# A change to a kernel

A Trainium2 kernel in Tile. Each change is traced through the code before it is run; then its result is given, and at the end why.

## The inputs

From the reference program:

~~~python
D_MODEL = 1024
BATCH = 1
SEQ = 512
DEPTH = 2
N_A_LAYERS = DEPTH // 2
N_B_LAYERS = DEPTH - N_A_LAYERS
HEAD_DIM = 64
MIX_WIDTH = D_MODEL
MEM_HEADS = 4
MEM_WIDTH = MEM_HEADS * HEAD_DIM
MAIN_WIDTH = MIX_WIDTH - MEM_WIDTH
CHUNK = 128
A_GROUPS = 6
A_GROUP_DIM = MAIN_WIDTH // A_GROUPS
FOX_HEADS = MAIN_WIDTH // HEAD_DIM
Q_BLOCK = 128
N_MEM = 256
D_FF = -(-8 * D_MODEL // (3 * 256)) * 256
RMS_EPS = 1e-6
LN_EPS = 1e-5
FORGET_BIAS = 4.0
kernel_name = "yoco_gmlp_fox_memory_hybrid"
_drawn_inputs = setup_inputs
def setup_inputs(seed: int = 0) -> dict:
    key = jax.random.key(seed)
    ks = jax.random.split(key, 24)
    f32 = jnp.float32
    def dense(k, shape, fan_in):
        return jax.random.normal(k, shape, f32) * (fan_in ** -0.5)
    def gain(k, shape):
        return 1.0 + 0.05 * jax.random.normal(k, shape, f32)
    x = jax.random.normal(ks[0], (BATCH, SEQ, D_MODEL), f32)
    mem = jax.random.normal(ks[1], (BATCH, N_MEM, D_MODEL), f32)
    w_shared_kv = jnp.concatenate([
        dense(ks[19], (D_MODEL, 2 * MAIN_WIDTH), D_MODEL),
        0.1 * dense(ks[20], (D_MODEL, FOX_HEADS), D_MODEL)], axis=-1)
    return {
        'x': x,
        'mem': mem,
        'ln_mix_pre': gain(ks[2], (DEPTH, D_MODEL)),
        'ln_mix_post': gain(ks[3], (DEPTH, D_MODEL)),
        'ln_ffn_pre': gain(ks[4], (DEPTH, D_MODEL)),
        'ln_ffn_post': gain(ks[5], (DEPTH, D_MODEL)),
        'ln_mem': gain(ks[6], (DEPTH, D_MODEL)),
        'w_mem_kv': dense(ks[7], (DEPTH, D_MODEL, 2 * MEM_WIDTH), D_MODEL),
        'w_out': dense(ks[8], (DEPTH, MIX_WIDTH, D_MODEL), MIX_WIDTH),
        'w_ffn_gate': dense(ks[9], (DEPTH, D_MODEL, D_FF), D_MODEL),
        'w_ffn_up': dense(ks[10], (DEPTH, D_MODEL, D_FF), D_MODEL),
        'w_ffn_down': dense(ks[11], (DEPTH, D_FF, D_MODEL), D_FF),
        'w_in_a': dense(ks[12], (N_A_LAYERS, D_MODEL, 2 * MAIN_WIDTH + MEM_WIDTH), D_MODEL),
        'w_spatial': dense(ks[13], (N_A_LAYERS, A_GROUPS, CHUNK, CHUNK), CHUNK),
        'b_spatial': 1.0 + 0.05 * jax.random.normal(ks[14], (N_A_LAYERS, A_GROUPS, CHUNK), f32),
        'ln_v_g': gain(ks[15], (N_A_LAYERS, MAIN_WIDTH)),
        'ln_v_b': 0.02 * jax.random.normal(ks[16], (N_A_LAYERS, MAIN_WIDTH), f32),
        'ln_shared': gain(ks[17], (D_MODEL,)),
        'w_shared_kv': w_shared_kv,
        'b_forget': FORGET_BIAS + 0.1 * jax.random.normal(ks[18], (FOX_HEADS,), f32),
        'w_in_b': dense(ks[21], (N_B_LAYERS, D_MODEL, MAIN_WIDTH + MEM_WIDTH), D_MODEL),
    }
def setup_inputs(seed=0):
    import zlib
    import numpy as np
    out = dict(_drawn_inputs(seed))
    spreads = {}
    factors = {'ln_mem': 5.18,
     'ln_v_b': 5.969,
     'b_forget': 28.472,
     'b_spatial': 2.788,
     'ln_v_g': 4.021,
     'ln_shared': 8.0}
    for name, (base, spread) in spreads.items():
        noise = np.random.default_rng([zlib.crc32(name.encode()), seed]).standard_normal(out[name].shape)
        drawn = base * np.exp(spread * noise) if base else spread * noise
        out[name] = jnp.asarray(drawn.astype(out[name].dtype))
    for name, factor in factors.items():
        out[name] = (out[name] * factor).astype(out[name].dtype)
    return out
~~~

## The kernel

This version passes the check below. Parts that the changes do not touch are left out, as marked.

~~~python
from contextlib import ExitStack, contextmanager
import concourse.bass as bass
import concourse.tile as tile
from concourse import mybir
from concourse._compat import with_exitstack
F32 = mybir.dt.float32
F32R = mybir.dt.float32r
BF16 = mybir.dt.bfloat16
AF = mybir.ActivationFunctionType
ALU = mybir.AluOpType
AX = mybir.AxisListType
PSUM = bass.MemoryType.PSUM
P = 128
T = 512
D = 1024
KT = 8
TB = T // P
NMEM = 256
MAIN = 768
NG = 6
HID = 22
HEADS = 12
MH = 4
RMS_EPS = 1e-6
LN_EPS = 1e-5
NEG = -1.0e30
WIDE = 256 + HEADS
G_MIX_PRE, G_MIX_POST, G_FFN_PRE, G_FFN_POST, G_MEM, G_SHARED = 0, 2, 4, 6, 8, 10
HALVES = ((0, 256), (256, 512))
FULL = (0, 512)
RA, R0, RB, R1, U0 = (0.6,0.4,0.25,0.45,6)
ORDER = (6, 7, 0, 1, 2, 3, 4, 5)
@with_exitstack
def hybrid(ctx: ExitStack, tc: tile.TileContext, i: dict, out: bass.AP):
    nc = tc.nc
    cp = ctx.enter_context(tc.tile_pool(name="const", bufs=1))
    ap = ctx.enter_context(tc.tile_pool(name="acts", bufs=36))
    yp = ctx.enter_context(tc.tile_pool(name="plain", bufs=12))
    tp = ctx.enter_context(tc.tile_pool(name="temps", bufs=4))
    wp = ctx.enter_context(tc.tile_pool(name="weights", bufs=4))
    sp = ctx.enter_context(tc.tile_pool(name="small", bufs=8))
    pp = ctx.enter_context(tc.tile_pool(name="psum", bufs=3, space=PSUM))
    dp = ctx.enter_context(tc.tile_pool(name="scratch", bufs=1, space=bass.MemoryType.DRAM))
    n_of = {}
    last_load, last_exp, last_split, last_hi, last_turn = [None], [None], [None], [None], [None]
    def name(s):
        n_of[s] = n_of.get(s, 0) + 1
        return f"{s}_{n_of[s]}"
    def act(s, dt=F32R, shape=(P, T)):
        return ap.tile(list(shape), dt, tag="a", name=name(s))
    def plain(s, shape=(P, T), dt=F32):
        return yp.tile(list(shape), dt, tag="y", name=name(s))
    def prob(s, shape=(P, T)):
        return tp.tile(list(shape), F32, tag="p", name=name(s), bufs=6)
    def temp(s, shape=(P, T), tag="t", bufs=4, dt=F32):
        return tp.tile(list(shape), dt, tag=tag, name=name(s), bufs=bufs)
    def small(s, n=4, dt=F32):
        return sp.tile([P, n], dt, tag=f"s{n}", name=name(s))
    def ps(tag, shape=(P, T), s="ps"):
        return pp.tile(list(shape), F32, tag=tag, name=name(s), bufs=2 if tag == "tr" else 3)
    V, A, PE, G = nc.vector, nc.scalar, nc.tensor, nc.gpsimd
    idle = temp("idle", dt=BF16)
    V.memset(idle, 0.0)
    o = ps("tr", s="idle")
    for _ in range(11):
        PE.matmul(o, idle[:, :P], idle, start=True, stop=True)
    gains = cp.tile([P, 11 * 8 + 8], F32, name="gains")
    nc.scalar.dma_start(gains, i["gains"])
    def gain(block, k):
        c = block * KT + k
        return gains[:, c : c + 1]
    ident = cp.tile([P, P], F32, name="ident")
# ... lines 73 to 76 left out
    tri = cp.tile([P, T], F32R, name="tri")
    G.affine_select(out=tri, in_=tmp, pattern=[[1, T]], compare_op=ALU.is_ge,
                    fill=0.0, base=0, channel_multiplier=-1)
    ident_b = cp.tile([P, P], BF16, name="ident_b")
# ... lines 81 to 85 left out
    neg = cp.tile([P, P], BF16, name="neg")
    V.tensor_copy(neg, neg_f[:, :P])
    avg = cp.tile([P, 1], F32, name="avg")
    V.memset(avg, 1.0 / D)
    mhalf = cp.tile([P, 4], F32, name="mhalf")
    V.memset(mhalf, -0.5)
    rms_eps = cp.tile([P, 1], F32, name="rms_eps")
    V.memset(rms_eps, RMS_EPS)
    early = cp.tile([P, 1], F32, name="early")
    A.activation(early, avg, AF.Copy, scale=2.0)
    def pair_of_parts(n=512, aside=False):
        if aside:
            return act("whi"), act("wlo")
        return tuple(wp.tile([P, 2 * WIDE], F32R, tag=t, name=name("w" + t), bufs=8)[:, :n] for t in ("hi", "lo"))
    def cut(pair, w):
        return [(pair[0][:, d : d + w], pair[1][:, d : d + w]) for d in range(0, pair[0].shape[1], w)]
    def raw_tile():
        return wp.tile([P, 1024], F32, tag="raw", name=name("raw"), bufs=4)
    def load(dst, src):
        last_load[0] = nc.sync.dma_start(dst, src)
        credit[1] += credit[0]
        while credit[1] >= 1:
            credit[1] -= 1
            sums_ahead()
    def loaded(src):
        raw = raw_tile()
        load(raw, src)
        return raw
    two_sums, to_sum, credit = {}, [], [0, 0]
    def order_of_sums(layer):
        gates = lambda m: [("w_gate", layer, m)]
        ups = lambda m: [("w_up", layer, m)]
        downs = lambda k: [("w_down", layer, k), ("w_down", layer, k + 2)]
        for k0 in range(2, 22, 4):
            to_sum.extend(gates(k0) + (downs(k0 - 4) if k0 > 2 else []) + ups(k0) + gates(k0 + 2) + ups(k0 + 2))
    def sums_ahead():
        if to_sum:
            w, layer, m = to_sum.pop(0)
            both = two_sums[w, layer, m] = dp.tile([P, 1040], F32, tag=name("sums"), name=name("sums"))[:, :1024]
# ... lines 125 to 135 left out
    def sums_of(*key):
        while key not in two_sums:
            sums_ahead()
        return two_sums[key]
    def prepared(src, shape, eng=None):
        raw = wp.tile([P, 1024], F32, tag="raw", name=name("raw"), bufs=4)
        n = shape[0] * shape[1]
        dst = raw[:, :n].rearrange("p (a b) -> p a b", a=src.shape[1]) if len(src.shape) == 3 else raw[:, :n]
        load(dst, src)
        return weight_parts(raw, shape, eng)
    def weight_parts(raw, shape, eng=None):
        n = shape[0] * shape[1]
        parts = []
        for d in range(0, n, 512):
            pair = pair_of_parts(min(512, n - d))
            split(raw[:, d : min(d + 512, n)], *pair, eng)
            parts += cut(pair, shape[1])
        return parts
    def moving_pair(src, aside=False):
        raw = wp.tile([P, 1024], F32, tag="raw", name=name("raw"), bufs=4)
        load(raw.rearrange("p (m c) -> p m c", m=4), src)
        four = raw.rearrange("p (m k c) -> p m k c", m=4, k=2)
        parts = []
        for x in range(2):
            hi, lo = (t.rearrange("p (m c) -> p m c", m=4) for t in pair_of_parts(aside=aside))
            split(four[:, :, x, :], hi, lo)
            parts.append((hi, lo))
        return parts
    def out_weights(layer, kp, dh, aside=False):
        return moving_pair(i["w_out"][layer, 4 * dh : 4 * dh + 4, :, 256 * kp : 256 * kp + 256]
                           .rearrange("m p c -> p m c"), aside)
    def down_weights(layer, k, dh, aside=False):
        return moving_pair(i["w_down"][layer, 4 * dh : 4 * dh + 4, :, k : k + 2, :]
                           .rearrange("m p k c -> p m (k c)"), aside)
    def token_products(o, x, w, tb, start, stop):
        c = slice(tb * P, (tb + 1) * P)
        mm3(o.rearrange("p (m c) -> p m c", c=P), (x[0][:, c], x[1][:, c]), w, start, stop)
    def mm3(o, w, x, start, stop, more=False):
        PE.matmul(o, w[0], x[0], start=start, stop=False, skip_group_check=more)
        PE.matmul(o, w[0], x[1], start=False, stop=False, skip_group_check=more)
        return PE.matmul(o, w[1], x[0], start=False, stop=stop, skip_group_check=more)
# ... lines 177 to 179 left out
        def step(b, k):
            return mm3(outs[b], ws[b][k], (xs[k][0][:, c0:c1], xs[k][1][:, c0:c1]), k == 0, k == nk - 1)
# ... lines 182 to 191 left out
    def queue(blocks):
        fs, loads = [], {}
        for load, some in blocks:
            loads.setdefault(max(len(fs) - 3, 0), []).append(load)
            fs += some
        def run(n):
            for f in (*loads.get(n, ()), fs[n]):
                f()
        return [lambda n=n: run(n) for n in range(len(fs))]
    def take(pieces, n):
        some = pieces[:n]
        del pieces[:n]
        return some
    @contextmanager
    def behind(*some):
        with ExitStack() as stack:
            for x in some:
                stack.enter_context(tc.issue_after(x.ins))
            yield
    def later(src_dst):
        with tc.issue_after(last_load[0].ins):
            for dst, src in src_dst:
                nc.sync.dma_start(dst, src)
    def split(src, hi, lo, eng=None):
        last_hi[0] = A.copy(hi, src)
        last_split[0] = last_hi[0], (eng or V).tensor_sub(lo, src, hi)
    def scaled_parts(src, g, hi, lo):
        last_hi[0] = A.activation(hi, src, AF.Copy, scale=g)
        V.scalar_tensor_tensor(out=lo, in0=src, scalar=g, in1=hi, op0=ALU.mult, op1=ALU.subtract)
    def broadcast(r4, tbs, o, c0):
        for tb in tbs:
            PE.transpose(o[:, tb * P - c0 : (tb + 1) * P - c0], r4[:, tb : tb + 1].to_broadcast([P, P]), ident)
    def rsqrt(dst, src, n):
        G.tensor_tensor(out=dst, in0=src, in1=mhalf[:, :n], op=ALU.pow)
    class Norm:
        def __init__(self, width=T):
            self.r4 = small("r4")
            self.acc, self.width = None, width
        def add(self, src):
            if self.acc is None:
                self.acc = temp("acc", tag="acc", bufs=2)
                A.activation(self.acc, src, AF.Square)
            else:
                sq = temp("sq")
                A.activation(sq, src, AF.Square)
                V.tensor_add(self.acc, self.acc, sq)
        def finish(self, cols):
            c0, c1 = cols
            tbs = range(c0 // P, c1 // P)
            t0, t1 = c0 // P, c1 // P
            st = ps("tr", (P, 4), s="st")
            for tb in tbs:
                some = self.sums(tb, cols)
                for n, sq in enumerate(some):
                    PE.matmul(st[:, tb : tb + 1], sq, avg, start=n == 0, stop=n == len(some) - 1)
            v = small("var")
            V.tensor_scalar_add(v[:, t0:t1], st[:, t0:t1], RMS_EPS)
            rsqrt(self.r4[:, t0:t1], v[:, t0:t1], t1 - t0)
        def sums(self, tb, cols):
            return [self.acc[:, c + tb * P : c + (tb + 1) * P] for c in range(0, T, self.width)]
        def spread(self, cols, dst=None):
            c0, c1 = cols
            rb = ps("tr", (P, c1 - c0), s="rb")
            broadcast(self.r4, range(c0 // P, c1 // P), rb, c0)
            if dst is None:
                return rb
            V.tensor_copy(dst[:, c0:c1], rb)
    class PairNorm(Norm):
        def __init__(self):
            self.r4 = small("r4")
            self.sq = {}
        def pair(self, j, cols):
            c0, c1 = cols
            self.sq[j, cols] = prob("sq", (P, 2, 256))
            A.activation(self.sq[j, cols], h[:, 2 * j : 2 * j + 2, c0:c1], AF.Square)
            if j:
                V.tensor_add(self.sq[0, cols], self.sq[0, cols], self.sq[j, cols])
            if j == KT // 2 - 1:
                one, two = (self.sq[0, cols][:, x, :] for x in range(2))
                V.tensor_add(one, one, two)
        def sums(self, tb, cols):
            return [self.sq[0, cols][:, 0, tb * P - cols[0] : (tb + 1) * P - cols[0]]]
    h = cp.tile([P, KT, T], F32, name="h")
    rbc = cp.tile([P, T], F32, name="rbc")
    def normed_parts(block, k, cols, hi, lo):
        c0, c1 = cols
        scaled_parts(h[:, k, c0:c1], gain(block, k), hi[:, c0:c1], lo[:, c0:c1])
    def parts(s):
        return [(act(f"{s}hi"), act(f"{s}lo")) for _ in range(KT)]
    mem_kv = []
    rmem = cp.tile([P, NMEM], F32, name="rmem")
    r4m = cp.tile([P, 2], F32, name="r4m")
    def load_mem():
        tiles = [plain("mem", (P, 2, NMEM)) for _ in range(KT // 2)]
        for k2, t in enumerate(tiles):
            nc.sync.dma_start(t, i["mem"][:, 2 * k2 : 2 * k2 + 2, :])
        return tiles
    def mem_sums(memt):
        norm = Norm(NMEM)
        for t in memt:
            norm.add(t.rearrange("p a b -> p (a b)"))
        return norm
    def rows(j):
        return slice(64 * j, 64 * j + 64), slice(64 - 64 * j, 128 - 64 * j)
    def stacked(f, cols, q, eng=None):
        c0, c1 = cols
        for j in range(2):
            own, other = rows(j)
            A.copy(q[j][own, c0:c1], f[own, c0:c1])
            (eng or V).tensor_sub(q[j][other, c0:c1], f[own, c0:c1], q[j][own, c0:c1])
    def mem_key_weights(layer):
        return [prepared(i["w_mem_k"][layer, m], (KT, P)) for m in range(2)]
    def mem_inputs(layer, memt):
        xs = []
        for k in range(KT):
            t = act("mparts", shape=(P, 2, NMEM))
            scaled_parts(memt[k // 2][:, k % 2, :], gain(G_MEM + layer, k), t[:, 0, :], t[:, 1, :])
            xs.append((t[:, 0, :], t[:, 1, :]))
        return xs
    def mem_project(layer, xs, wk):
        keys = []
        wv = [prepared(i["w_mem_v"][layer, kh], (4, 256)) for kh in range(2)]
        for m in range(2):
# ... lines 315 to 317 left out
            for j in range(2):
                own, other = rows(j)
                both = act("memk", shape=(P, 2, NMEM))
                A.copy(both[own, 0, :], kf[own, :])
                V.tensor_sub(both[own, 1, :], kf[own, :], both[own, 0, :])
                if layer:
                    G.dma_start(both[other, :, :].bitcast(F32), both[own, :, :].bitcast(F32))
                else:
                    A.copy(both[other, 0, :], kf[own, :])
                    V.tensor_sub(both[other, 1, :], kf[own, :], both[own, 0, :])
                keys.append(both)
# ... lines 329 to 340 left out
    def store(src, mixed, m):
        mixed[m] = act("mixedhi"), act("mixedlo")
        split(src, *mixed[m])
    joined = {}
    def join(o, mixed, m, j):
        own, _ = rows(j)
        if j == 0:
            mixed[m] = act("mixedhi"), act("mixedlo")
            f = joined[m] = temp("f", tag="acc", bufs=2)
        else:
            f = temp("f")
        A.copy(f[:64, :], o[64:, :])
        V.tensor_add(joined[m][own, :], o[:64, :], f[:64, :])
        if j:
            return lambda: split(joined[m], *mixed[m])
    class Softmax:
        def __init__(self):
            self.nmx, self.sm = small("nmx"), small("sm")
            self.p, self.tr = {}, {}
        def weigh(self, tb, lg, p):
            c = slice(tb, tb + 1)
            V.reduce_max(out=self.nmx[:, c], in_=lg, axis=AX.X, negate=True)
            last_exp[0] = A.activation(p, lg, AF.Exp, bias=self.nmx[:, c], accum_out=self.sm[:, c])
            self.p[tb] = p
        def norm(self, tb):
            if tb % 2:
                return
            V.reciprocal(self.sm[:, tb : tb + 2], self.sm[:, tb : tb + 2])
            for x in (tb + 1, tb):
                V.tensor_scalar_mul(self.p[x], self.p[x], self.sm[:, x : x + 1])
        def turn(self, n, pieces):
            tr = ps("tr", s="tr")
            hi, lo = temp("pT", dt=F32R), temp("pT", dt=F32R)
            for at, src in enumerate(pieces):
                PE.transpose(tr[:, at * P : (at + 1) * P], src, ident)
            w = len(pieces) * P
            split(tr[:, :w], hi[:, :w], lo[:, :w])
            last_turn[0] = last_hi[0]
            self.tr[n] = hi, lo
    class MemHead(Softmax):
        def __init__(self, layer, pr, j, q, dst):
            super().__init__()
            self.kv, self.pr, self.j, self.q, self.dst = mem_kv[layer], pr, j, q[pr], dst
            self.blocks = (0, 1)
        def logits(self, tb):
            if tb % 2:
                self.two = prob("mp", (P, 2, NMEM))
            lg = ps("lg", (P, NMEM), s="mlg")
            c = slice(tb * P, (tb + 1) * P)
            q, k = self.q[self.j], self.kv[0][2 * self.pr + self.j]
            PE.matmul(lg, q[:, c], k[:, 0, :], start=True, stop=False)
            PE.matmul(lg, q[:, c], k[:, 1, :], start=False, stop=True)
            self.weigh(tb, lg, self.two[:, tb % 2, :])
        def transpose(self, b):
            self.turn(b, [self.p[tb][:, b * P : (b + 1) * P] for tb in range(TB)])
        def values(self, b):
            if b == 0:
                self.o = ps("lg", s="mo")
            v = self.kv[1][b][:, 2 * self.pr + self.j, :, :].rearrange("p a b -> p (a b)")
            for n, part in enumerate(self.tr[b]):
                PE.matmul(self.o, v, part, start=(b, n) == (0, 0), stop=(b, n) == (1, 1))
            if b == 1:
                return join(self.o, self.dst, 6 + self.pr, self.j)
    class FoxHead(Softmax):
        TURNS = ((0,), (1, 3), (2,))
        def __init__(self, pr, j, vals, dst):
            super().__init__()
            self.pr, self.j, self.vals, self.dst = pr, j, vals, dst
            self.blocks = (0, 1, 2)
        def logits(self, tb):
# ... lines 411 to 413 left out
            lg = ps("lg", s="lg")
            PE.matmul(lg[:, :n], qa[:, c], ka[:, :n], start=True, stop=False)
            PE.matmul(lg[:, :n], qc[:68, c], kc[:68, :n], start=False, stop=False)
            PE.matmul(lg[:, c], ident_b, neg, start=False, stop=True)
            if tb:
                self.room = prob("p")
            if tb == 2:
                self.beside = self.room
            at = 384 if tb == 0 else 0
            self.weigh(tb, lg[:, :n], (self.beside if tb == 0 else self.room)[:, at : at + n])
        def transpose(self, b):
            self.turn(b, [self.p[tb][:, sb * P : (sb + 1) * P] for sb in self.TURNS[b] for tb in range(sb, TB)])
        def values(self, b):
# ... lines 427 to 429 left out
            for sb in self.TURNS[b]:
                n = T - sb * P
                v = self.vals[:, sb, self.j, :, :].rearrange("p a b -> p (a b)")
                for x, part in enumerate(self.tr[b]):
                    PE.matmul(self.o[:, sb * P :], v, part[:, at : at + n],
                              start=(sb, x) == (0, 0), stop=(sb, x) == (2, 1))
# ... lines 436 to 438 left out
    def attend(heads, before={}, between={}):
        steps = ("T0", "S3", "F0", "T1", "S2", "N3", "F1", "V0", "S1", "N2", "T2", "F2", "S0", "N1", "V1", "N0",
                 "F3", "V2", "F4")
        r, late = None, []
        for n, u in enumerate(list(heads) + [None]):
            more = list(between.get(n, ()))
# ... lines 445 to 447 left out
            for what in steps:
                x = int(what[1])
                if what[0] == "F":
                    for f in late + ahead[:1] + more[done : due[x]]:
                        f()
                    late, ahead = [], ahead[1:]
                    done = due[x]
                elif what[0] in "SN":
                    if u:
                        (u.logits if what[0] == "S" else u.norm)(x)
                elif r and x in r.blocks:
                    rest = (r.transpose if what[0] == "T" else r.values)(x)
                    if rest:
                        late.append(rest)
            assert not ahead
            r = u
        for f in late:
            f()
    def mem_heads(layer, q, mixed):
        heads = [MemHead(layer, pr, j, q, mixed) for pr in range(2) for j in range(2)]
        return heads
    def layer_a():
# ... lines 470 to 472 left out
        raws = [wp.tile([P, 1024], F32, tag="raw", name=name("raw"), bufs=4) for _ in range(4)]
        def some_weights(raw, src, half, parts, w):
            c = slice(512 * half, 512 * half + 512)
            last_load[0] = nc.sync.dma_start(raw[:, c], src[:, c])
            pair = pair_of_parts()
            split(raw[:, c], *pair)
            parts.extend(cut(pair, w))
        def query_weights(m, half):
            some_weights(raws[m], i["w_a_q"][m], half, wq[m], P)
        def first_value_weights(n):
            some_weights(raws[2 + n // 2], i["w_a_v"][0, n // 2], n % 2, w0, 256)
        def tokens(k):
            nc.sync.dma_start(h[:, k, :], i["x"][:, k, :])
            normed_parts(G_MIX_PRE, k, FULL, *a[k])
        def first_values(k):
            for tk in range(TB):
                c = slice(tk * P, (tk + 1) * P)
                mm3(first_sums[tk // 2][:, tk % 2, :], (a[k][0][:, c], a[k][1][:, c]), w0[k],
                    k == 0 and tk % 2 == 0, k == KT - 1, True)
        def queries(m, k):
            mm3(outs[m], wq[m][k], a[k], k == 0, k == KT - 1)
# ... lines 494 to 523 left out
            def load():
                for kh in range(2):
                    w.extend(prepared(i["w_a_v"][j, kh], (4, 256)))
            def piece(tk, kh):
                if kh == 0:
                    o.append(ps("mm", (P, 256), s="v"))
                c = slice(tk * P, (tk + 1) * P)
                for k in range(4 * kh, 4 * kh + 4):
                    mm3(o[tk], (a[k][0][:, c], a[k][1][:, c]), w[k], k == 0, k == KT - 1)
                if kh:
                    if tk % 2 == 0:
                        vg[j, tk // 2] = plain("vg", (P, 2, 256))
                    A.activation(vg[j, tk // 2][:, tk % 2, :], o[tk], AF.Copy, scale=pre.r4[:, tk : tk + 1])
            return load, [lambda tk=tk, kh=kh: piece(tk, kh) for tk in range(TB) for kh in range(2)]
        with tc.tile_pool(name="sgu", bufs=1) as lp:
            bsp = lp.tile([P, NG, P], F32, name="bsp")
# ... lines 540 to 572 left out
            vrows = lp.tile([2 * NG, P], F32, name="vrows")
            vcols = lp.tile([P, 2 * NG], F32, name="vcols")
# ... lines 575 to 577 left out
            wsf = wp.tile([P, 1024], F32, tag="raw", name="wsf", bufs=4)
# ... lines 579 to 585 left out
            def spatial_parts():
                for g in range(0, NG, 2):
                    both = wp.tile([P, 2 * WIDE], F32R, tag="hi" if g else "lo", name=name("whi"), bufs=8)[:, :512] \
                        .rearrange("p (a b c) -> p a b c", a=2, b=2)
                    split(wsf[:, g * P : (g + 2) * P].rearrange("p (a c) -> p a c", a=2), both[:, :, 0, :], both[:, :, 1, :])
                    ws.extend(both[:, n] for n in range(2))
            def spatial_bias():
                o = ps("tr", (P, 2 * NG), s="vcols")
                PE.transpose(o, vrows, ident[: 2 * NG, : 2 * NG])
                V.tensor_copy(vcols, o)
# ... lines 596 to 607 left out
            mv = lp.tile([P, TB, 2], F32, name="mv")
# ... lines 609 to 611 left out
            def gate_weights(n):
                while len(wu) < min(n, NG):
                    wu.append(prepared(i["w_a_u"][len(wu)], (KT, P)))
            def gate_piece(k):
                if k == 0:
                    gate_weights(1)
                    gate.append(ps("mm"))
                mm3(gate[0], wu[0][k], a[k], k == 0, k == KT - 1)
            def gate_inputs(m):
                gate_weights(m + 2)
                [o] = group([wu[m]], a, FULL, ["lg"]) if m else gate
                us.append(plain("u"))
                V.tensor_mul(us[m], o, rbc)
                A.activation(us[m], us[m], AF.Gelu_apprx_tanh)
# ... lines 626 to 633 left out
            def stats():
                for tk in range(TB):
                    st = sp.tile([P, 3, 6], F32, tag="bn", name=name("bn"))
                    for j in range(3):
                        V.bn_stats(out=st[:, j, :], in_=vg[j, tk // 2][:, tk % 2, :])
                    V.bn_aggr(out=mv[:, tk, :], in_=st)
                V.tensor_scalar_add(rv, mv[:, :, 1], LN_EPS)
                rsqrt(rv, rv, 4)
                V.scalar_tensor_tensor(out=nb, in0=mv[:, :, 0], scalar=-1.0, in1=rv, op0=ALU.mult, op1=ALU.mult)
# ... lines 643 to 656 left out
            def spatial(g):
                t = temp("s", (P, TB, P))
                c = slice((g % 2) * P, (g % 2 + 1) * P)
                for tp2 in range(2):
                    o = ps("mm", (P, 2, 2, P), s="s")
                    hi, lo = vp[g // 2, tp2]
                    for n in range(2):
                        PE.matmul(o[:, n], hi[:, n, c], ws[g], start=True, stop=False)
                        PE.matmul(o[:, n, 1, :], lo[:, n, c], ws[g][:, 0, :], start=False, stop=True)
                    two = t[:, 2 * tp2 : 2 * tp2 + 2, :]
                    V.scalar_tensor_tensor(out=two, in0=o[:, :, 0, :], scalar=vcols[:, g : g + 1],
# ... lines 668 to 693 left out
    def tail_of(xs, load, ys, eps=None, last=False, turned_sign=False):
# ... lines 695 to 697 left out
        def tail(tb, halfway=None, ahead=None):
            if not ws:
                for dh in range(2):
                    for kp in range(nk // 2):
# ... lines 702 to 708 left out
            for n, (dh, m0, m1) in enumerate(at):
# ... lines 710 to 722 left out
                if n == len(at) - 1:
                    V.scalar_tensor_tensor(out=v[:, c], in0=one, scalar=run, in1=eps[:, c] if eps is not None else rms_eps,
                                           op0=ALU.add, op1=ALU.add)
                elif n:
# ... lines 727 to 744 left out
    def turned(ys, k, tbs, out):
        for n, tb in enumerate(tbs):
            PE.transpose(out[:, n * P : (n + 1) * P], ys[tb][k // 4][:, k % 4 * P : (k % 4 + 1) * P], ident)
    def residual(o, k, cols, post):
        c0, c1 = cols
        V.scalar_tensor_tensor(out=h[:, k, c0:c1], in0=o, scalar=gain(post, k), in1=h[:, k, c0:c1],
                               op0=ALU.mult, op1=ALU.add)
    def out_part(layer, mixed):
        ys = [[None] * 2 for _ in range(TB)]
        def block(dh):
            w, o = [], []
            def load():
                for kp in range(2):
                    w.extend(out_weights(layer, kp, dh))
            def piece(tb, n):
                if n == 0:
                    o.append(ps("mm", s="y"))
                for k in range(2 * n, 2 * n + 2):
                    token_products(o[tb], mixed[ORDER[k]], w[k], tb, k == 0, k == 3)
                if n == 1:
                    ys[tb][dh] = plain("y")
                    A.copy(ys[tb][dh], o[tb])
            return load, [lambda tb=tb, n=n: piece(tb, n) for tb in range(TB) for n in range(2)]
        return ys, [block(dh) for dh in range(2)]
    def mix_tail(layer, mixed, ys):
        return tail_of([mixed[k] for k in ORDER[4:]], lambda kp, dh, aside: out_weights(layer, 2 + kp, dh, aside), ys)
    def boundary(phase, post, pre, nnorm, dst, block, evac, scaled=None):
        tail, ys, tail_split = phase
        h0, h1 = HALVES
        xs = {} if scaled is not None else parts("xs")
        def turn(half, pairs):
            cols = HALVES[half]
            c0, c1 = cols
            for j in pairs:
                tr = ps("tr", s="yt")
                for x in range(2):
                    turned(ys, 2 * j + x, (2 * half, 2 * half + 1), tr[:, 256 * x : 256 * x + 256])
                for x in range(2):
                    residual(tr[:, 256 * x : 256 * x + 256], 2 * j + x, cols, post)
                    if scaled is None:
                        normed_parts(pre, 2 * j + x, cols, *xs[2 * j + x])
                if scaled is not None:
                    scaled[j, half] = plain("hs", (P, 2, 256))
                    for x in range(2):
# ... lines 789 to 793 left out
        def inputs(half):
            if scaled is not None:
                return [tuple(t[:, k % 2, :] for t in xs[k // 2, half]) for k in range(KT)]
            c0, c1 = HALVES[half]
            return [tuple(t[:, c0:c1] for t in xs[k]) for k in range(KT)]
        for tb in range(3):
            tail(tb)
        turn(0, range(2))
        tail(3, lambda: turn(0, (2,)), lambda: turn(0, (3,)))
        with behind(*tail_split[0]):
            ws = [block(n) for n in range(4)]
        outs = group(ws, inputs(0), h0, ["mm", "lg"] * 2, lag=4,
                     after={3: lambda: turn(1, range(2)), 5: lambda: turn(1, range(2, 4))})
        nnorm.finish(h0)
        def evacuate(outs=outs):
            nnorm.spread(h0, dst)
            evac(outs, h0)
        outs = group(ws[:2], inputs(1), h0, ["mm", "lg"], after={1: evacuate})
        nnorm.finish(h1)
        outs += group(ws[2:], inputs(1), h0, ["mm", "lg"])
        def close():
            nnorm.spread(h1, dst)
            evac(outs, h1)
        return xs, close
    def pair_parts(s, src, room=None):
        hi, lo = room or [act(f"{s}{n}", shape=(P, 2, 256)) for n in ("hi", "lo")]
        split(src, hi, lo)
        return hi, lo
    def combined(xs, scaled, xp):
        t3, d2, t4 = [], [], []
        for j in range(2):
            b11, b12, b21, b22 = (scaled[x] for x in ((j, 0), (j, 1), (j + 2, 0), (j + 2, 1)))
            V.tensor_sub(b11, b11, b12)
            V.tensor_sub(b12, b22, b12)
            t3.append(pair_parts("t3", b12))
            V.scalar_tensor_tensor(out=b22, in0=b11, scalar=-1.0, in1=b22, op0=ALU.mult, op1=ALU.subtract)
            d2.append(pair_parts("d2", b22))
            V.scalar_tensor_tensor(out=b21, in0=b22, scalar=-1.0, in1=b21, op0=ALU.mult, op1=ALU.subtract)
            t4.append(pair_parts("t4", b21, [xp.tile([P, 2, 256], F32R, tag="t4", name=name("t4")) for _ in range(2)]))
        def end():
            for j in range(2):
                split(scaled[j, 0], *xs[j, 1])
        halves = lambda pairs: [tuple(t[:, x, :] for t in p) for p in pairs for x in range(2)]
        quadrant = lambda j, half: halves([xs[j, half], xs[j + 1, half]])
        return (quadrant(0, 0), halves(t3), quadrant(2, 0), halves(d2), halves(t4), quadrant(2, 1), quadrant(0, 1)), end
    last_sum = [None, None]
    kept = []
    class Seven:
        def __init__(self, xs, w, layer, m, tag, rows, late=False):
            self.xs, self.tag, self.rows, self.late = xs, tag, rows, late
            both = loaded(sums_of(w, layer, m))
            raw = loaded(i[w][layer, m])
            self.a11, self.a12 = raw[:, :512], raw[:, 512:]
            self.s3, self.t = both[:, :512], both[:, 512:]
            self.a22 = temp("a22")
            nc.sync.dma_start(self.a22, i[w][layer, m + 1, :, 512:])
        def parts(self, src):
            pair = pair_of_parts()
            split(src, *pair)
            return pair
        def sums(self):
            tag = self.tag
            self.x, self.p = ps(tag, s="x"), ps(tag, (P, 256), s="a")
            self.q = ps(tag, (P, 256), s="e")
            self.s1, self.s2 = prob("s1"), prob("s2")
            self.w1 = self.parts(self.a11)
            self.w2 = self.parts(self.a12)
            V.tensor_add(self.a11, self.t, self.a11)
            V.tensor_add(self.a12, self.a11, self.a12)
        def product(self, o, w, n, more=False):
            for k, w in enumerate(cut(w, P)):
                mm3(o, w, self.xs[n][k], k == 0 and not more, k == KT // 2 - 1, more)
        def run(self, what):
            left, right = (slice(*c) for c in HALVES)
            s1, s2 = self.s1, self.s2
            if what == 1:
                self.product(self.p, self.w1, 0)
                A.copy(s1[:, left], self.p)
            elif what == 2:
                self.product(self.x[:, left], self.w2, 2)
                if not self.late:
                    V.tensor_add(s1[:, left], self.x[:, left], s1[:, left])
            elif what == 3 and self.late:
                self.product(self.x[:, right], self.parts(self.a12), 5)
            elif what == 3:
                self.product(self.p, self.parts(self.a12), 5, True)
                last_sum[0] = A.copy(s1[:, right], self.p)
            elif what == 4:
                self.product(self.q, self.parts(self.a22), 4, True)
                last_sum[1] = V.tensor_add(s2[:, left], self.q, s2[:, left])
            elif what == 5:
                self.product(self.p, self.parts(self.t), 6, True)
                A.copy(s1[:, right], self.p)
                V.tensor_add(s2[:, right], s1[:, right], s2[:, right])
            elif what == 6:
                self.product(self.p, self.parts(self.a11), 3, True)
                A.copy(s2[:, left], self.p)
            else:
                self.product(self.q, self.parts(self.s3), 1)
                A.copy(s2[:, right], self.q)
        def end(self):
            self.rows(1, self.s2)
            if self.late:
                V.tensor_add(self.s1, self.x, self.s1)
            self.rows(0, self.s1)
    def sevens(pair, plain_first, pending):
        if not plain_first:
            for n, make in enumerate(pair):
                if n and pending:
                    pending.pop()()
                u = make()
                u.sums()
                for n in (1, 7, 6, 2, 5, 4, 3):
                    u.run(n)
                u.end()
            return
        us = []
        for make in pair:
            us.append(make())
            us[-1].sums()
            for n in (1, 2, 3):
                us[-1].run(n)
        for some in ((7, 6), (4, 5)):
            for u in us:
                for n in some:
                    u.run(n)
        for u in us:
            u.end()
    def seven_forms(u0, u1, room):
        left, right = (slice(*c) for c in HALVES)
        t = temp("t3", tag="acc", bufs=2)
        V.tensor_sub(t[:, left], u1[:, right], u0[:, right])
        V.tensor_sub(u0[:, right], u0[:, left], u0[:, right])
        pairs = [(act("fhi"), act("flo")) for _ in range(3)]
        split(u0, *pairs[0])
        split(u1, *pairs[1])
        V.scalar_tensor_tensor(out=t[:, right], in0=u0[:, right], scalar=-1.0, in1=u1[:, right],
                               op0=ALU.mult, op1=ALU.subtract)
        split(t, *pairs[2])
        V.scalar_tensor_tensor(out=u1[:, left], in0=t[:, right], scalar=-1.0, in1=u1[:, left],
                               op0=ALU.mult, op1=ALU.subtract)
        split(u1[:, left], *room)
        half = lambda n, c: tuple(x[:, c] for x in pairs[n])
        return (half(0, left), half(2, left), half(1, left), half(2, right), tuple(room), half(1, right), half(0, right))
    class Down:
        def __init__(self, layer, k, forms):
            self.forms, self.w = forms, {}
            some = lambda dh: i["w_down"][layer, 4 * dh : 4 * dh + 4, :, k : k + 2, :].rearrange("m p k c -> p m (k c)")
            part = lambda dh, x: i["w_down"][layer, 4 * dh : 4 * dh + 4, :, k + x, :].rearrange("m p c -> p m c")
            four = lambda t: t.rearrange("p (m kc) -> p m kc", m=4)
            raw, both = raw_tile(), raw_tile()
            a22 = temp("a22").rearrange("p (m c) -> p m c", c=P)
            view = lambda t, x: four(t)[:, :, x * P : (x + 1) * P]
            load(both, sums_of("w_down", layer, k))
            load(four(raw), some(0))
            nc.sync.dma_start(a22, part(1, 1))
            self.a = view(raw, 0), view(raw, 1), view(both, 1), a22
            self.s3 = view(both, 0)
        def split(self, n, src):
            self.w[n] = pair_of_parts()
            split(src, *(t.rearrange("p (m c) -> p m c", c=P) for t in self.w[n]))
        def first(self):
            a11, a12, a21, a22 = self.a
            self.split(0, a11)
            self.split(1, self.s3)
            self.split(2, a12)
        def others(self, n):
            a11, a12, a21, a22 = self.a
            if n == 3:
                V.tensor_add(a11, a21, a11)
                self.split(3, a11)
            elif n == 4:
                self.split(4, a22)
            elif n == 5:
                V.tensor_add(a12, a11, a12)
                self.split(5, a12)
            else:
                self.split(6, a21)
    def down_sevens(layer, k0, forms, ys, ahead):
        ds = [Down(layer, k0, forms[0])]
        ds[0].first()
        with behind(*last_sum):
            ds.append(Down(layer, k0 + 2, forms[1]))
            ds[1].first()
        p, q = ([ps(tag, s=s) for tag in ("mm", "lg")] for s in ("p", "q"))
        start, end = k0 == 2, k0 == 14
        if start:
            kept[:] = [ps("tr", s="x") for _ in range(2)]
        x = kept
        def product(o, n, kps=(0, 1), more=False, last=True):
            for t in range(2):
                c = slice(t * P, (t + 1) * P)
                for kp in kps:
                    d = ds[kp]
                    mm3(o[t], tuple(part[:, c] for part in d.forms[n]), d.w[n],
                        kp == 0 and not more, kp == 1 and last, more or o is x)
        def give(o, half, dh):
            for t in range(2):
                y = ys[2 * half + t][dh]
                V.tensor_add(y, o[t], y)
        def weights(n):
            with behind(*last_sum):
                for d in ds:
                    d.others(n)
        product(p, 0, (0,))
        product(q, 1, (0,))
        product(x, 2, (0,), more=not start)
        product(p, 0, (1,))
        give(p, 0, 0)
        product(q, 1, (1,))
        give(q, 1, 1)
        weights(3)
        product(p, 3, more=True)
        give(p, 0, 1)
        product(x, 2, (1,), more=not start, last=end)
        if end:
            give(x, 0, 0)
        weights(6)
        product(p, 6, more=True)
        give(p, 1, 1)
        weights(4)
        product(q, 4, more=True)
        give(q, 0, 1)
        weights(5)
        ahead()
        product(p, 5, more=True)
        give(p, 1, 0)
    def feed_forward(layer, phase, xp, meanwhile=None):
# ... lines 1022 to 1024 left out
        def hidden(gate, up, f, cols):
            c0, c1 = cols
            n = c1 - c0
            gr = temp("gr")
            V.tensor_mul(gr[:, :n], gate, rb[:, c0:c1])
            s = temp("silu")
            A.activation(s[:, :n], gr[:, :n], AF.Silu)
            ff = temp("f")
            V.tensor_mul(ff[:, :n], up, s[:, :n])
            split(ff[:, :n], f[0][:, c0:c1], f[1][:, c0:c1])
        gates = [None, None]
        def gate_rows(row, g):
            V.tensor_mul(g, g, rb)
            A.activation(g, g, AF.Silu, scale=-1.0 if row else 1.0)
            gates[row] = g
        def up_rows(row, u):
            if row:
                V.scalar_tensor_tensor(out=u, in0=u, scalar=-1.0, in1=gates[1], op0=ALU.mult, op1=ALU.mult)
            else:
                V.tensor_mul(u, u, gates[0])
            if fs:
                split(u, *fs[len(fs) - 2 + row])
            elif row:
                gates[1] = u
            else:
                x = len(forms)
                forms.append(seven_forms(u, gates[1], [t[:, x, :] for t in rest]))
        fs = [(act("fhi"), act("flo")) for _ in range(2)]
        def first(n):
            return prepared(i["w_up" if n % 2 else "w_gate"][layer, n // 2], (KT, P))
        def evac_first(outs, cols):
            for m in range(2):
                hidden(outs[2 * m], outs[2 * m + 1], fs[m], cols)
# ... lines 1058 to 1072 left out
        def seven(m, n):
            return Seven(xs, "w_up" if n else "w_gate", layer, m, "lg" if n else "mm", up_rows if n else gate_rows, m == 2)
        def make_ahead(m, n):
            u = seven(m, n)
            made[m, n] = lambda: u
        pending = []
        credit[0] = R1 if layer else R0
        for gi, (k0, k1) in enumerate(groups):
# ... lines 1081 to 1088 left out
            if gi == len(groups) - 1:
# ... lines 1090 to 1096 left out
                return tail_of(fs, lambda kp, dh, aside, k0=k0: down_weights(layer, k0 + 2 * kp, dh, aside), ys, eps,
                               layer == 1, True)
            pending.append(lambda k0=k0, k1=k1, forms=forms:
                           down_sevens(layer, k0, forms, ys, lambda: make_ahead(k1, 1)))
    def layer_b(phase, fp):
# ... lines 1102 to 1105 left out
        def queries(m, o, cols):
            c0, c1 = cols
            f = qs[m] if m < 6 else temp("q")
            V.scalar_tensor_tensor(out=f[:, c0:c1], in0=o, scalar=0.125, in1=rbc[:, c0:c1],
                                   op0=ALU.mult, op1=ALU.mult)
            if m >= 6:
                stacked(f, cols, qm[m - 6])
        first = (6, 7, 0, 1)
        def evac_first(outs, cols):
            for m, o in zip(first, outs):
                queries(m, o, cols)
# ... lines 1117 to 1119 left out
        split_vals = [fp.tile([P, TB, 2, 2, 64], F32R, name=f"vals{n}") for n in range(2)]
        keys, vals, s_act = [], {}, []
        def shared_inputs(k0, k1):
            for k in range(k0, k1):
                s_act.append((act("shi"), act("slo")))
                normed_parts(G_SHARED, k, FULL, *s_act[k])
        def pair_block(src, xs, use):
            w, o = [], []
            def load():
                w.extend(prepared(src, (KT, P)))
            def piece(n):
                if n == 0:
                    o.append(ps("mm", s="qk"))
                for k in range(2 * n, 2 * n + 2):
                    mm3(o[0], w[k], xs[k], k == 0, k == KT - 1)
                if n == 3:
                    use(o[0])
            return load, [lambda n=n: piece(n) for n in range(4)]
        def query_block(m):
            return pair_block(i["w_b_q"][m], a, lambda o: queries(m, o, FULL))
        def key_block(m):
            def use(o):
                keys.append(act("k", F32))
                V.tensor_mul(keys[m], o, rbc)
            return pair_block(i["w_k"][m], s_act, use)
        wf = wp.tile([P, KT, HEADS], F32, tag="wf", name="wf", bufs=1)
        bf = cp.tile([P, HEADS], F32, name="bf")
        def fsmall(s, dt=F32):
            return sp.tile([P, TB, HEADS], dt, tag="fs", name=name(s), bufs=10)
# ... lines 1149 to 1165 left out
            def load():
                for kh in range(2):
                    w.extend(prepared(i["w_v"][j, kh], (4, 256)) if j else wide_weights(kh))
# ... lines 1169 to 1217 left out
        cc = tp.tile([P, T], F32R, tag="acc", name="cc", bufs=2)
        ch, cl, nh, nl = (cc[32 * n : 32 * n + HEADS, :] for n in range(4))
        A.copy(ch, cs[:HEADS, :])
        V.tensor_sub(cl, cs[:HEADS, :], ch)
        A.activation(nh, ch, AF.Copy, scale=-1.0)
# ... lines 1223 to 1227 left out
        def pair_split(pr):
            pair["q"], pair["k"] = pair_of_parts(), pair_of_parts()
            split(qs[pr], *pair["q"])
            split(keys[pr], *pair["k"])
        def head_parts(u, n):
            own, other = rows(u.j)
            qc, kc = qcs[n % 2], kcs[n % 2]
            u.parts = qa, qc, ka, kc = act("qa"), qc, act("ka"), kc
            (qh, ql), (kh, kl) = pair["q"], pair["k"]
            for dst, src in ((qa[own, :], qh), (qa[other, :], ql), (ka[own, :], kh), (ka[other, :], kh),
                             (qc[:64, :], qh), (kc[:64, :], kl)):
                nc.sync.dma_start(dst.bitcast(F32), src[own, :].bitcast(F32))
            nc.sync.dma_start(qc[66:68, :].bitcast(F32), cc[n : n + 33 : 32, :].bitcast(F32))
            nc.sync.dma_start(kc[64:66, :].bitcast(F32), cc[64 + n : 64 + n + 33 : 32, :].bitcast(F32))
        heads, before = [], {}
# ... lines 1243 to 1245 left out
            def values(u=u):
                for t2 in range(2):
                    src = vals[u.pr // 2, t2][:, :, (u.pr % 2) * P : (u.pr % 2 + 1) * P]
                    dst = u.vals[:, 2 * t2 : 2 * t2 + 2]
                    split(src.rearrange("p a (b c) -> p a b c", b=2), dst[:, :, :, 0, :], dst[:, :, :, 1, :])
# ... lines 1251 to 1258 left out
        for n, c in zip(range(8, 13), (1, 3, 4, 4, 4)):
            between[n] = between.get(n, []) + take(more, c)
        assert not fill and not more
        attend(heads, before, between)
        credit[0] = 0
# ... lines 1264 to 1267 left out
    def memory():
        xs = mem_inputs(1, load_mem())
        yield
        mem_kv.append(mem_project(1, xs, mem_key_weights(1)))
        yield
    gain_rows = []
    def end_gains():
        yield
        for dh in range(2):
            o = ps("tr", s="gr")
            for m in range(4):
                PE.transpose(o[:, m * P : (m + 1) * P],
                             gain(G_FFN_POST + 1, 4 * dh + m).to_broadcast([P, P]), ident)
            gain_rows.append(plain("gr"))
            A.copy(gain_rows[dh], o)
        yield
    with tc.tile_pool(name="ffn0", bufs=4) as xp:
        phase = feed_forward(0, phase, xp, memory())
    with tc.tile_pool(name="fox", bufs=1) as fp:
        phase = layer_b(phase, fp)
    with tc.tile_pool(name="ffn1", bufs=4) as xp:
        tail, ys, _ = feed_forward(1, phase, xp, end_gains())
    def give(tb, order, final=False):
        c = slice(tb * P, (tb + 1) * P)
        for n, some in enumerate(order):
            tr = ps("tr" if n < 2 else ("mm", "lg")[n - 2], s="yt")
            for x, k in enumerate(some):
                turned(ys, k, (tb,), tr[:, x * P : (x + 1) * P])
            k0, k1 = some[0], some[-1] + 1
            if final:
                to = h[:, k0:k1, c]
                V.tensor_add(to, tr[:, : (k1 - k0) * P].rearrange("p (a b) -> p a b", b=P), to)
            else:
                for x, k in enumerate(some):
                    residual(tr[:, x * P : (x + 1) * P], k, (c.start, c.stop), G_FFN_POST + 1)
            (nc.scalar if final and n == 3 else nc.sync).dma_start(out[:, k0:k1, c], h[:, k0:k1, c])
    for tb in range(TB):
        parts = iter((range(4), range(4, 8)))
        done = lambda: give(tb - 1, (next(parts),))
        tail(tb, done if tb == TB - 1 else None)
        for some in parts if tb else ():
            give(tb - 1, (some,))
    give(TB - 1, (range(4, 6), range(2), range(6, 8), range(2, 4)), True)
def _blocks(w):
    k, m = w.shape
    return w.reshape(k // P, P, m // P, P).transpose(2, 1, 0, 3)
def _moving(w):
    m = w.shape[1]
    return w.reshape(2, 4, P, m // 256, 256).transpose(3, 0, 2, 1, 4)
def kernel(**inputs):
# ... lines 1318 to 1353 left out
    aps = {n[3:]: nc.dram_tensor(n, a.shape, mybir.dt.from_np(a.dtype), kind="ExternalInput").ap()
           for n, a in arrays.items()}
    out = nc.dram_tensor("out", (P, KT, T), F32, kind="ExternalOutput").ap()
# ... lines 1357 to 1362 left out
~~~

## The check

Each version is built for the chip and then run in the instruction-level simulator with its race detector on. The run must end, and the outputs must be finite and agree with the reference within bounds. A version can fail by a data race, a semaphore race, a deadlock, NaN or inf, wrong values, a read of memory that it has not written, or a refusal by the build. The simulator fills memory that was never written with NaN and refuses most reads of bytes that still belong to an earlier tile. Tile gives a tile its slot at its first write; tiles of one tag take their slots in the order in which the code first writes them, while other ready work may be reordered; a deadlock over slots is found when the kernel is built.

## Change 1, to the kernel above

~~~diff
--- before.py
+++ after.py
@@ -853,8 +853,8 @@
             return pair
         def sums(self):
             tag = self.tag
-            self.x, self.p = ps(tag, s="x"), ps(tag, (P, 256), s="a")
-            self.q = ps(tag, (P, 256), s="e")
+            self.x, self.p = ps(tag, (P, 256), s="x"), ps(tag, (P, 256), s="a")
+            self.q = ps(tag, s="e")
             self.s1, self.s2 = prob("s1"), prob("s2")
             self.w1 = self.parts(self.a11)
             self.w2 = self.parts(self.a12)
@@ -868,33 +868,33 @@
             s1, s2 = self.s1, self.s2
             if what == 1:
                 self.product(self.p, self.w1, 0)
-                A.copy(s1[:, left], self.p)
+                A.copy(self.x, self.p)
             elif what == 2:
-                self.product(self.x[:, left], self.w2, 2)
-                if not self.late:
-                    V.tensor_add(s1[:, left], self.x[:, left], s1[:, left])
+                self.product(self.x, self.w2, 2, True)
+                A.copy(s1[:, left], self.x)
             elif what == 3 and self.late:
-                self.product(self.x[:, right], self.parts(self.a12), 5)
+                self.beside = ps("tr", (P, 256), s="b")
+                self.product(self.beside, self.parts(self.a12), 5)
+                A.copy(s1[:, right], self.beside)
             elif what == 3:
                 self.product(self.p, self.parts(self.a12), 5, True)
                 last_sum[0] = A.copy(s1[:, right], self.p)
             elif what == 4:
-                self.product(self.q, self.parts(self.a22), 4, True)
-                last_sum[1] = V.tensor_add(s2[:, left], self.q, s2[:, left])
+                self.product(self.q[:, left], self.parts(self.a22), 4, True)
+                last_sum[1] = V.tensor_add(s2, self.q, s2)
             elif what == 5:
                 self.product(self.p, self.parts(self.t), 6, True)
-                A.copy(s1[:, right], self.p)
-                V.tensor_add(s2[:, right], s1[:, right], s2[:, right])
+                A.copy(self.q[:, right], self.p)
             elif what == 6:
                 self.product(self.p, self.parts(self.a11), 3, True)
                 A.copy(s2[:, left], self.p)
             else:
-                self.product(self.q, self.parts(self.s3), 1)
-                A.copy(s2[:, right], self.q)
+                self.product(self.q[:, left], self.parts(self.s3), 1)
+                A.copy(s2[:, right], self.q[:, left])
         def end(self):
             self.rows(1, self.s2)
             if self.late:
-                V.tensor_add(self.s1, self.x, self.s1)
+                V.tensor_add(self.s1[:, 256:], self.p, self.s1[:, 256:])
             self.rows(0, self.s1)
     def sevens(pair, plain_first, pending):
         if not plain_first:
@@ -913,7 +913,7 @@
             us[-1].sums()
             for n in (1, 2, 3):
                 us[-1].run(n)
-        for some in ((7, 6), (4, 5)):
+        for some in ((7, 6), (5, 4)):
             for u in us:
                 for n in some:
                     u.run(n)
~~~

### Trace

1. The diff, hunk by hunk.
- `sums`: `self.x` shrinks from (P, 512) to (P, 256) and `self.q` grows from (P, 256) to (P, 512). Both stay in the tag "mm" or "lg".
- `run(1)`: P1 is copied by ScalarE from PSUM `p` into PSUM `x`, no longer into `s1` left.
- `run(2)`: the product goes into `x` with `more=True`, then `x` is copied to `s1` left.
- `run(3)` late: the product goes into a new "tr" tile `beside`, then into `s1` right.
- `run(4)`: `q` left takes the product, and one 512-wide add updates `s2`.
- `run(5)`: `p` is copied into `q` right.
- `run(7)`: uses `q` left.
- `end` late: adds `p` into `s1` right.
- `sevens`: the plain order becomes (7, 6), (5, 4).

2. Shapes and space. A PSUM tile is padded to one bank, and 512 fp32 fill one bank, so the count stays 3 "mm" + 3 "lg" + 2 "tr" = 8. Each product output is 256 wide: `x`, `p`, `q[:, left]`, `beside`. The space closes at once.

3. Operand legality. `A.copy(self.x, self.p)` and `A.copy(self.q[:, right], self.p)` read and write PSUM from ScalarE in fp32, which the Trainium skill's PSUM page allows with 4-byte writes. `V.tensor_add(s2, self.q, s2)` has one PSUM input, and so does the late add with `self.p`. No VectorE instruction gets two PSUM tensors.

4. Algebra in the ordinary order `(1, 7, 6, 2, 5, 4, 3)`, writing Pn for product n.
- 1: p = P1, x = P1.
- 7: q left = P7, s2 right = P7.
- 6: p = P1+P6, s2 left = P1+P6.
- 2: x = P1+P2 if it accumulates, s1 left = x.
- 5: p = P1+P6+P5, q right = p.
- 4: q left = P7+P4, s2 = [P1+P6+P7+P4, P7+P1+P6+P5].
- 3: p gains P3, s1 right = P1+P6+P5+P3.

The old code gives s1 = [P1+P2, P1+P6+P5+P3] and the same s2. They are equal, provided step 2 adds.

5. Algebra for the late pair: 1, 2, 3, then 7, 6, then 5, 4. Product 3 goes to `beside`, so `p` stays P1. After 6 and 5, p = P1+P6+P5. Product 4 needs `q` right, which 5 writes; the reordering to `(5, 4)` supplies it, since otherwise `V.tensor_add(s2, self.q, s2)` would read an unwritten half. At `end`, s1 right = P3 + p. s1 left is already x = P1+P2. This agrees with the old result too.

6. Are all bytes of `s1` and `s2` written before being read? `s1` left is written by 2 and right by 3, both before `end`. `s2` left is written by 6 and right by 7, both before 4. The old reads of `s1` in 2 and 5 are gone. No hole remains.

7. The central question: does `self.product(self.x, self.w2, 2, True)` add to P1? With `more=True`, `k == 0 and not more` is false, so no matmul on `x` carries `start`. The PSUM page says a ScalarE write neither sets nor clears written-bits, and a matmul without the start flag adds where the bit is set and overwrites where it is clear. So the earlier occupant of the bank decides. Columns 0 to 255 must have their bits set.

8. Occupants in the steady state.
- Old `p` tiles: start over 0-255, bits set.
- New `q`: the only start is in 7 on `q[:, left]`, which clears the bank and then sets 0-255.
- New `x`: matmuls set 0-255 and no start follows.
- `down_sevens` `p` and `q` tiles under "mm" and "lg": `token` columns by a 512-wide weight operand, all columns set.

Whatever slot `x` receives among these, the bits are set and step 2 adds.

9. Occupants before the first Seven of a layer. Dangerous ones exist: `spatial` starts `o[:, 0]` and then `o[:, 1]`, which leaves columns 0-255 clear. Fox logits for tb = 0 start a group of only 128 columns in "lg". Do these reach `x`? `boundary` runs `group` afterwards with `["mm", "lg"] * 2`: two slots of each tag in half 0. Half 1 begins with `["mm", "lg"]` before `after={1: evacuate}` has read half 0, so the third slot of each tag is taken then. The products are 256 wide by `h0`, with `k == 0` as start. All three slots of both tags therefore hold a 256-wide finished group. The allocation inside `group` is left out, but `step` shows the start and the columns.

10. Later users before the Sevens could disturb this. `memory()` runs `mem_project`, whose accumulating lines are partly left out, and `tail` is partly left out too but precedes `group`. `end_gains` uses only "tr". If `mem_project` leaves an "mm" or "lg" bank whose second start cleared the left half, and that bank passes straight to `x`, P1 would be lost. No printed line shows such a pattern, so this stays open rather than a finding.

11. Group check: is a group without a start refused? `mm3` passes `skip_group_check=more` to all three matmuls, and `p` already takes such products after its closed group. The check is skipped for `x` as well.

12. Ordering of new accesses. In 1, `p` is read and `x` written by ScalarE. Product 2 writes `x` on TensorE, and the same tile orders them. `q` is one bank written by PE in 7, by ScalarE in 5 and by PE in 4; same-bank pairs of two engines are serialized within the tensor. The next start on `q` belongs to another tile. No collision follows.

13. "tr" slots. `beside` exists only for `m == 2`. Each of the two is copied out at once by `A.copy(s1[:, right], self.beside)`. `kept` takes both "tr" slots only in `down_sevens` at `k0 == 2`, after the first pairs; `pending` receives that call only after the pair's work. When layer 1 begins, the layer 0 `kept` has had its last read, `give(x, 0, 0)` at `k0 == 14`. No cycle forms.

14. "p" slots. First writes now come as s2, then s1 in the ordinary order (7 before 2). A gate and an up hold four of six slots; the next gate takes the other two, and the next up needs tiles whose last readers, in `up_rows` and `seven_forms`, stand earlier in the code. "mm" or "lg" first writes become p, x, q, three tiles in three slots, with all previous readers earlier. The slots close.

15. `last_sum`. Entry 0 is still set in non-late 3, and entry 1 in 4. Both precede the `pending.pop()()` that uses `behind(*last_sum)`, since a non-late gate Seven runs first there. The edges point backwards in the code.

16. Weighing. No certain fault was found. The riskiest access is the accumulation onto ScalarE-written `x`. It closes in the steady state by the start in `self.product(self.q[:, left], self.parts(self.s3), 1)` and the 256-wide `p`. If a hidden user leaves the bits clear, the result would be finite wrong values. The forecast is a pass.

Verdict before the run: it passes the check (chance of passing: 70 in 100).

### Result

The version passed the check.

## Why change 1 passed

A near version read memory that it had not written, or went out of bounds:

~~~text
RuntimeError: Attempt to read data for psum tensor e_1_2557 (id: 119) accessed memory that's potentially conflicting with
  - y_39_2528 (line 60, id: 115)
~~~

From that version to this one:

~~~diff
--- before.py
+++ after.py
@@ -914,5 +914,5 @@
             for n in (1, 2, 3):
                 us[-1].run(n)
-        for some in ((7, 6), (4, 5)):
+        for some in ((7, 6), (5, 4)):
             for u in us:
                 for n in some:
~~~

The easiest place to break is the single 512-wide read `V.tensor_add(s2, self.q, s2)` in `run(4)`. Before the change each half of `s2` was finished separately and `q` was 256 wide. Now `q`'s left half comes from products 7 and 4 by matmul, and its right half only from `A.copy(self.q[:, right], self.p)` in `run(5)`. Step 5 must therefore come first. The ordinary order `(1, 7, 6, 2, 5, 4, 3)` already had that; the plain branch needs `((7, 6), (5, 4))`.

The near version differs only there, with `(4, 5)`. Its `run(4)` read `q`'s right half before anything wrote it. The message names `e_1_2557`, the first tile made with `s="e"`, which is `q`, and says the bytes conflict with `y_39_2528`, an earlier tile. The failing instruction is not named, but that `tensor_add` is the only read of `q`'s right half: the other read of `q`, in `run(7)`, takes the left half that product 7 has just written.

The rule comes from the check and the message: the simulator refuses most reads of bytes that still belong to an earlier tile, this `tensor_add` among them.

The second risk is `self.product(self.x, self.w2, 2, True)`, which must add to a ScalarE copy. By the skill's PSUM page, engine writes leave the written-bits alone and a matmul without the start flag adds where they are set. In later Sevens the slot's earlier tiles leave columns 0 to 255 set; the run's correct values agree for the first.

The trace in hindsight. The decisive step is 5: it states that product 4 needs `q` right, that 5 writes it, and that the reordering prevents an unwritten read, which the near run shows. Steps 4 and 5 recount correctly: `s1` = [P1+P2, P1+P6+P5+P3] and `s2` = [P1+P6+P7+P4, P1+P6+P5+P7], as in the old code.

Step 9 rested on the left-out `group`, step 10 on `mem_project` and `tail`, and steps 13 to 15 partly on the left-out order of pairs in `feed_forward`. The pass settles, for the simulator, that `x` kept P1 and that no slot cycle forms. What the near version would compute on a chip is not run.

To carry over. When two half-width PSUM updates are merged into one full-width read, check in every call order, special branches included, that each half is written before that read. Where a matmul without a start follows an engine's write, check also which earlier matmul left the written-bits set.
